# A change to a kernel

A Trainium2 kernel in raw Bass. Each change is traced through the code before it is run; then its result is given, and at the end why.

## The inputs

From the reference program:

~~~python
D_MODEL = 1024
BATCH = 1
SEQ = 256
DEPTH = 2
GRID_W = 64
CTX_LEN = 256
D_MIX = D_MODEL
GROUP_W = D_MIX // 4
GLA_HEADS = 4
GLA_DV = GROUP_W // GLA_HEADS
GLA_DK = GLA_DV // 2
GLA_QK_W = GLA_HEADS * GLA_DK
GLA_GATE_RANK = 16
GLA_GATE_NORM = 16.0
GLA_CHUNK = 64
CONF_WIDTH = 31
SC_WIDTH = 3
POOL_WINDOWS = (2, 4, 8, 16)
POOL_GROUPS = 4
POOL_GW = GROUP_W // POOL_GROUPS
N_GROUPS = 4
EXPERTS_PER_GROUP = 8
N_EXPERTS = N_GROUPS * EXPERTS_PER_GROUP
TOP_K_INNER = 2
D_EXPERT = D_MODEL // 2
MOE_BLOCK = 256
NORM_EPS = 1e-6
IN_SPLITS = (GLA_QK_W, GLA_QK_W, GROUP_W, GROUP_W, GLA_GATE_RANK, GLA_GATE_RANK,
             2 * GROUP_W, GROUP_W, GROUP_W, GROUP_W, GROUP_W)
N_IN = 2 * GLA_QK_W + 2 * GLA_GATE_RANK + 8 * GROUP_W
kernel_name = 'hybrid_parallel_group_flow_block'
_drawn_inputs = setup_inputs
def setup_inputs(seed: int = 0) -> dict:
    key = jax.random.key(seed)
    keys = iter(jax.random.split(key, 32))
    def rnd(shape, scale):
        return jax.random.normal(next(keys), shape, jnp.float32) * scale
    L, D = DEPTH, D_MODEL
    return {
        'x': rnd((BATCH, SEQ, D), 1.0),
        'c': rnd((BATCH, D), 1.0),
        'ctx': rnd((BATCH, CTX_LEN, D), 1.0),
        'c_ctx': rnd((D,), 1.0),
        'w_mod': rnd((L, D, 6 * D), 0.5 * D ** -0.5),
        'b_mod': rnd((L, 6 * D), 0.02),
        'g_norm1': 1.0 + rnd((L, D), 0.05),
        'g_norm2': 1.0 + rnd((L, D), 0.05),
        'w_in': rnd((L, D, N_IN), D ** -0.5),
        'gla_w_gate_f': rnd((L, GLA_GATE_RANK, GLA_QK_W), GLA_GATE_RANK ** -0.5),
        'gla_b_gate_f': rnd((L, GLA_QK_W), 0.1),
        'gla_w_gate_b': rnd((L, GLA_GATE_RANK, GLA_QK_W), GLA_GATE_RANK ** -0.5),
        'gla_b_gate_b': rnd((L, GLA_QK_W), 0.1),
        'gla_g_out': 1.0 + rnd((L, GROUP_W), 0.05),
        'conf_w_dw': rnd((L, CONF_WIDTH, GROUP_W), CONF_WIDTH ** -0.5),
        'conf_b_dw': rnd((L, GROUP_W), 0.02),
        'conf_ln_g': 1.0 + rnd((L, GROUP_W), 0.05),
        'conf_ln_b': rnd((L, GROUP_W), 0.02),
        'sc_w_dw': rnd((L, SC_WIDTH, GROUP_W), SC_WIDTH ** -0.5),
        'pool_w': rnd((L, POOL_GROUPS, POOL_GW, POOL_GW), POOL_GW ** -0.5),
        'pool_scale': 1.0 + rnd((L, GROUP_W), 0.1),
        'w_out': rnd((L, D_MIX, D), D_MIX ** -0.5),
        'router_w_group': rnd((L, D, N_GROUPS), D ** -0.5),
        'router_b_group': rnd((L, N_GROUPS), 0.01),
        'router_w_expert': rnd((L, D, N_EXPERTS), D ** -0.5),
        'router_b_expert': rnd((L, N_EXPERTS), 0.01),
        'expert_w_in': rnd((L, N_EXPERTS, D, 2 * D_EXPERT), D ** -0.5),
        'expert_w_out': rnd((L, N_EXPERTS, D_EXPERT, D), D_EXPERT ** -0.5),
        'g_final': 1.0 + rnd((D,), 0.05),
    }
def setup_inputs(seed=0):
    import zlib
    import numpy as np
    out = dict(_drawn_inputs(seed))
    spreads = {}
    factors = {'c_ctx': 2.983,
     'gla_w_gate_f': 2.752,
     'gla_b_gate_f': 5.475,
     'gla_w_gate_b': 3.403,
     'gla_b_gate_b': 8.0,
     'gla_g_out': 5.184,
     'conf_b_dw': 5.134,
     'conf_ln_g': 5.796,
     'conf_ln_b': 21.34,
     'router_b_group': 14.404,
     'router_b_expert': 21.91,
     'pool_scale': 3.177}
    for name, (base, spread) in spreads.items():
        noise = np.random.default_rng([zlib.crc32(name.encode()), seed]).standard_normal(out[name].shape)
        drawn = base * np.exp(spread * noise) if base else spread * noise
        out[name] = jnp.asarray(drawn.astype(out[name].dtype))
    for name, factor in factors.items():
        out[name] = (out[name] * factor).astype(out[name].dtype)
    return out
~~~

## The kernel

This version passes the check below. Parts that the changes do not touch are left out, as marked.

~~~python
import numpy as np
from contextlib import ExitStack
import concourse.bass as bass
from concourse import mybir
ALU = mybir.AluOpType
ACT = mybir.ActivationFunctionType
F32 = mybir.dt.float32
BF16 = mybir.dt.bfloat16
I32 = mybir.dt.int32
U32 = mybir.dt.uint32
AX_X = mybir.AxisListType.X
P = 128
D = 1024
KT = D // P
DEPTH = 2
SEQ = 256
CTX = 256
XT_TILES = SEQ // P
TILES = (SEQ + CTX) // P
GRID_W = 64
ROWS = SEQ // GRID_W
# ... lines 22 to 27 left out
GATE_NORM = 16.0
# ... lines 29 to 34 left out
NG = 4
EPG = 8
NE = NG * EPG
# ... lines 38 to 45 left out
V_CB, V_LG, V_LB, V_SC, V_PS = CONF_K, CONF_K + 1, CONF_K + 2, CONF_K + 3, CONF_K + 3 + SC_K
# ... lines 47 to 50 left out
PADW = 8
PX = GRID_W + 2 * PADW
POOL_X = ROWS * PX
# ... lines 54 to 58 left out
    at = 0
# ... lines 60 to 66 left out
CONST_N = _const_layout()
# ... lines 68 to 110 left out
def gla_steps(l):
    nt = layer_tiles(l)
    last = nt - 1
    steps = [("scores", 0), ("scores", 1), ("pre", 0, 0), ("pre", 0, 1), ("o", 0), ("mod", 10), ("mod", 11)]
    for t in range(1, nt):
        if t + 1 < nt:
            steps.append(("scores", t + 1))
        steps.append(("o", t))
        if t == 1:
            steps.append(("modT", 5))
# ... lines 121 to 134 stand in the diff
    for name, *args in gla_steps(l):
        if name == "scores":
# ... lines 137 to 142 stand in the diff
            jobs.append(((name, *args), readers[name]))
    return jobs
def psum_jobs(l, opened=False):
    nt = layer_tiles(l)
    jobs = []
    norms = [(("norm", 0, k), "AD"[k % 2]) for k in range(KT)]
# ... lines 149 to 155 stand in the diff
    jobs += [(("vec",), "D")]
# ... lines 157 to 166 left out
    jobs += [(("mod", 8), "A"), (("mod", 9), "A")]
# ... lines 168 to 180 stand in the diff
class PsumJobs:
    def __init__(self, jobs):
        self.keys = [k for k, _ in jobs]
        self.readers = [c for _, c in jobs]
        self.at = {k: i for i, k in enumerate(self.keys)}
# ... lines 186 to 192 left out
        self.last = {}
        self.where = {}
        self.next = 0
    def lay_out(self, order):
        held = {b: -1 for b in range(8)}
        for key in order:
# ... lines 199 to 205 left out
        self.where = {}
    def add(self, key, slot):
        self.count[slot] += 16
        self.where[key] = (slot, self.count[slot])
def stream(l):
    keys = [(l, "win", n) for n in (0, 1, 2, 4, 3)] + [(l, "mod", 4), (l, "mod", 5)]
    if l == 0:
        keys = [(0, "mod", 0)] + keys[0:1] + [(0, "mod", n) for n in (1, 2, 3)] + keys[1:]
    keys += [(l, "wout", 0)] * (l == 0) + [(l, "mod", 6), (l, "mod", 7)] + [(l, "wout", 0)] * (l > 0)
    keys += [(l, "mod", 8), (l, "mod", 9), (l, "wout", 1), (l, "mod", 10), (l, "mod", 11)]
    if l + 1 < DEPTH:
        keys += [(l + 1, "mod", n) for n in range(4)]
    return keys
# ... lines 219 to 225 left out
def build(nc, t_in, out):
    ctx = ExitStack()
    with ctx:
        def sb(name, shape, dt=F32):
            return ctx.enter_context(nc.sbuf_tensor(name, shape, dt))
        def sem(name):
            return ctx.enter_context(nc.semaphore(name))
        SLOT = 4 * D
        ring = sb("ring", [P, 6 * SLOT])
        X = sb("resid", [P, TILES, D])
# ... lines 236 to 241 left out
        cst = sb("cst", [P, CONST_N])
# ... lines 243 to 249 left out
        wrt = sb("wrt", [P, KT, NE + NG])
# ... lines 251 to 254 left out
        modv = sb("modv", [P, 2, 2, 2, KT])
# ... lines 256 to 267 left out
        banks = ctx.enter_context(nc.psum_tensor("bank", [P, 8, 512], F32))
        PS = [banks[:, i, :] for i in range(8)]
        hd = nc.dram_tensor("h_rows", [4 * TILES * P, QTR], F32, kind="Internal").ap()
        gd = nc.dram_tensor("gate_rows", [2 * 2 * DEPTH, D], F32, kind="Internal").ap()
        def const(name, parts=P):
            a, n = CONST_COLS[name]
            return cst[0:parts, a:a + n]
# ... lines 275 to 277 left out
        def bc(ap, axis, n):
            v = ap.unsqueeze(axis)
            shape = list(v.shape)
            shape[axis] = n
            return v.broadcast_to(shape)
        ident = const("ident")
        ones = const("ones")
        slot = [ring[:, s * SLOT:(s + 1) * SLOT] for s in range(6)] + [states[:, :], work[:, 6144 - SLOT:], actT[:, :]]
        aT = actT[:, :].rearrange("p (k t) -> p k t", k=KT)
        bg_rows = actT[0:3 * KT * DEPTH, 0:P]
        xn = work[:, 0:4096].rearrange("p (t d) -> p t d", t=TILES)
# ... lines 289 to 299 left out
        S = states[:, :].rearrange("p (i c n) -> p i c n", i=2, c=NCH)
# ... lines 301 to 303 left out
        htok = states[:, 0:4096].rearrange("p (t d) -> p t d", t=TILES)
# ... lines 305 to 320 left out
        sm = Small()
        ss = sm(TILES)
        rstd = sm(TILES)
        sso = sm(TILES * HEADS)
        ro = sm(TILES * HEADS)
# ... lines 326 to 332 stand in the diff
        pos = sm(2 * TILES).rearrange("p (j t) -> p j t", j=2)
        cnt = sm(17)
# ... lines 335 to 341 left out
        lgT = work[:, 3072:3584]
# ... lines 343 to 347 left out
        made, read_a, read_d = sem("made"), sem("read_a"), sem("read_d")
        slot_ready = [sem(f"slot_ready{s}") for s in range(9)]
        s_c = sem("conditions_loaded")
        s_cst = sem("constants_loaded")
# ... lines 352 to 365 left out
        s_modv = sem("modulation_ready")
        s_gvec = sem("gate_columns_ready")
        s_ss = sem("squares_summed")
        s_rstd = sem("rstd_ready")
        s_so, s_ro = sem("o_squares_summed"), sem("o_rstd")
        s_xn = sem("normed")
# ... lines 372 to 379 left out
        s_qbd = sem("q_by_heads")
# ... lines 381 to 386 stand in the diff
        s_M = sem("choices_ready")
# ... lines 388 to 396 left out
        b_idx, b_xs, b_t1, b_xeT, b_hid, b_raw, b_t2, b_sil, b_hT, b_out, b_ye, b_sel, b_scA, b_scB, b_evA, b_evB = [
            [sem(f"b_{n}{l}") for l in range(DEPTH)] for n in b_names]
# ... lines 399 to 407 left out
        jobs = PsumJobs([j for l in range(DEPTH) for j in psum_jobs(l)])
        jobs.lay_out([k for l in range(DEPTH) for k, _ in psum_jobs(l, opened=True)])
        chunks = Ring()
# ... lines 411 to 417 left out
        LAYER_T = [layer_tiles(l) for l in range(DEPTH)]
        def take(eng, l, *key):
            i = jobs.at[(l,) + key]
            eng.wait_ge(made, i + 1)
            return PS[jobs.where[(l,) + key]]
        def done(ins, who, l, *key):
            i = jobs.at[(l,) + key]
            jobs.taken[who].append(i)
            assert jobs.taken[who] == sorted(jobs.taken[who]) and jobs.upto[i][who] == len(jobs.taken[who]), key
            return ins.then_inc(read_a if who == "A" else read_d, 1)
        def got(eng, who, l, *key):
            eng.wait_ge(read_a if who == "A" else read_d, jobs.upto[jobs.at[(l,) + key]][who])
# ... lines 430 to 436 left out
        def norm_base(l, n):
            return sum(TILES + LAYER_T[i] for i in range(l)) + TILES * n
        wmod = [t_in["w_mod"][l].rearrange("(p k) n -> p k n", k=KT) for l in range(DEPTH)]
        win = [t_in["w_in"][l].rearrange("(k p) n -> p k n", k=KT) for l in range(DEPTH)]
        wout = [t_in["w_out"][l].rearrange("(k p) n -> p k n", p=P) for l in range(DEPTH)]
# ... lines 442 to 457 left out
        def route(dve, link, tt, ts, stt, quarter, first_tokens, l, nt):
            N = nt * P
# ... lines 460 to 470 stand in the diff
            link(red(gm, lg, ALU.max))
# ... lines 472 to 475 left out
            link(red(cm, c4, ALU.max))
# ... lines 477 to 484 stand in the diff
                link(stt(t2, t1, 0.0, rev32, ALU.is_ge, ALU.mult))
# ... lines 486 to 518 left out
                done(dve.tensor_copy(xtab[0:1, 3 * PLACES:3 * PLACES + 1], bank[0:1, 2 * NE:2 * NE + 1]), "D", l, "blocks")
# ... lines 520 to 522 left out
                done(dve.tensor_copy(ahead_of[0:NE, :], bank[0:NE, 0:2]), "D", l, "blocks")
# ... lines 524 to 544 left out
            for j in range(2):
# ... lines 546 to 554 stand in the diff
            if not more:
                bank = take(dve, l, "lists")
                done(dve.tensor_copy(xrow[0:1, 0:3 * PLACES + 2], bank[0:1, 0:3 * PLACES + 2]), "D", l, "lists")
# ... lines 558 to 574 left out
            ts(gtab[:, 0:MAX_BLOCKS], f0, const("qrow"), None, ALU.add).then_inc(s_tab, 1)
# ... lines 576 to 581 stand in the diff
# ... lines 582 to 590 left out
        def load_modulation(eng, l):
            b = t_in["b_mod"][l].rearrange("(i p k) -> p i k", p=P, k=KT)
            eng.dma_start(bmod[:, :, :], b).then_inc(s_mpar, 16)
            eng.dma_start(gnorm[:, :], t_in["g_norm2"][l].rearrange("(p k) -> p k", k=KT)).then_inc(s_mpar, 16)
# ... lines 595 to 624 left out
        def _(sp):
# ... lines 626 to 629 left out
            for l in range(DEPTH):
# ... lines 631 to 665 left out
                def expert_chunk(e, c, s):
# ... lines 667 to 672 left out
                    sp.dma_start(dst, src).then_inc(slot_ready[s], 16)
                if l + 1 < DEPTH:
                    ahead = (0, 1), (0, 0), (0, 2), (2, 1), (1, 0), (2, 0), (2, 2), (1, 1), (1, 2)
                else:
# ... lines 677 to 709 stand in the diff
                with sp.Fori(1, NE // 3 if l + 1 < DEPTH else turns_in_all(sp)) as turn:
# ... lines 711 to 715 left out
            for t in range(XT_TILES):
                sp.wait_ge(s_fin, t + 1)
                sp.dma_start(out[0, t * P:(t + 1) * P, :], X[:, t, :]).then_inc(s_out, 16)
            sp.wait_ge(s_out, 16 * XT_TILES)
# ... lines 720 to 722 left out
            def link(ins):
                steps[0] += 1
                ins.then_inc(s_pool, 1)
                pool.wait_ge(s_pool, steps[0])
# ... lines 727 to 846 left out
        def _(act):
            steps = [0]
            def link(ins):
                steps[0] += 1
                ins.then_inc(s_act, 1)
                act.wait_ge(s_act, steps[0])
            def copy(o, i, func=ACT.Copy, **kw):
                return act.activation(o, i, func, **kw)
            act.dma_start(cst[:, 0:INV], t_in["consts"][:, 0:INV]).then_inc(s_cst, 16)
# ... lines 856 to 862 left out
# ... lines 863 to 868 stand in the diff
                rows = msb[:, :].rearrange("p (k q) -> p k q", k=KT)[:, :, 64 * (n % 2):64 * (n % 2 + 1)]
                done(copy(rows, bank[:, :].rearrange("p (q k) -> p k q", k=KT)), "A", l, "mod", n)
            def quarter_rows(l, q, name):
                half = slice(512 * (q % 2), 512 * (q % 2 + 1))
                done(copy(msb[:, half], take(act, l, name, q)), "A", l, name, q)
            def root_of_squares(l, n, t):
                if n == 1:
                    act.wait_ge(s_res, sum(LAYER_T[:l]) + t + 1)
                elif l and t < LAYER_T[l - 1]:
                    act.wait_ge(s_comb, 2 * l - 1 + (t // 2 if LAYER_T[l - 1] == TILES else t))
                    act.wait_ge(s_gend, l)
# ... lines 880 to 902 stand in the diff
                vs = 2 if l < DEPTH - 1 else 1
# ... lines 904 to 915 stand in the diff
                            part = aT[:, 2 * q, 256 * v:256 * v + 256]
                            ins = copy(part, part, ACT.Identity, bias=modv[:, 0, 0, v, 2 * q:2 * q + 1],
                                       scale=modv[:, 0, 1, v, 2 * q:2 * q + 1])
# ... lines 919 to 925 stand in the diff
# ... lines 926 to 991 left out
                def squares(t):
                    bank = take(act, l, "o", t)
                    sq = ex[:, t % 2, 0:2, :].rearrange("p t c -> p (t c)")
                    if t >= 2:
                        act.wait_ge(s_y, sum(LAYER_T[:l]) + t - 1)
                    done(copy(sq, bank[:, 0:256], ACT.Square), "A", l, "o", t)
                    act.wait_ge(s_so, n_y + t + 1)
# ... lines 999 to 1015 stand in the diff
                    for h in range(2):
                        bank = take(act, l, "htok", t, h)
                        done(copy(htok[:, t, 512 * h:512 * (h + 1)], bank[:, :]), "A", l, "htok", t, h)
# ... lines 1019 to 1026 stand in the diff
                copy(rr[3][:, 0:nt], rr[2][:, 0:nt], ACT.Exp).then_inc(s_eg, 1)
# ... lines 1028 to 1030 left out
                for b in range(2):
                    bank = take(act, l, "first", b)
                    copy(xg[:, b, :], bank[:, 0:QTR]).then_inc(s_xg, 1)
# ... lines 1034 to 1036 left out
                with act.Fori(0, count) as k:
                    act.wait_ge(b_hid[l], k + 1)
                    copy(raw, PS[1][:, 0:256]).then_inc(b_raw[l], 1)
                    act.wait_ge(b_t2[l], k + 1)
# ... lines 1041 to 1047 stand in the diff
            tr = pe.transpose
            freed = {"A": 0, "D": 0}
            def clear(l, *key):
                p = jobs.last[(l,) + key]
                if p >= 0:
                    for c in jobs.readers[p]:
                        if jobs.upto[p][c] > freed[c]:
                            freed[c] = jobs.upto[p][c]
                            pe.wait_ge(read_a if c == "A" else read_d, freed[c])
                return PS[jobs.where[(l,) + key]]
            def open_(l, *key):
                i = jobs.at[(l,) + key]
                assert i == jobs.next, (key, jobs.keys[jobs.next])
                jobs.next += 1
                return clear(l, *key)
# ... lines 1063 to 1071 left out
            def mod_product(l, n, name="mod"):
                w = chunk(l + (name == "next"), "mod", n)
                bank = open_(l, name, n)
                for k in range(KT):
                    g = 32 * (k % 4)
                    ins = mm(bank[g:g + 32, :], csil[:, k, :], w[:, k, :], start=k < 4, stop=k >= 4)
                ins.then_inc(made, 1)
            def mod_T(l, i, name="mod"):
                got(pe, "A", l, name, 2 * i + 1)
                for h in range(2):
                    bank = open_(l, name + "T", i, h)
# ... lines 1083 to 1100 stand in the diff
                def quarter_T(q):
                    got(pe, "A", 0, "mod", q)
                    bank = open_(0, "modT", q)
                    for j in range(4):
# ... lines 1105 to 1114 stand in the diff
                        if key == ("cgate", 0):
# ... lines 1116 to 1118 left out
                    return ins.then_inc(made, 1)
# ... lines 1120 to 1134 stand in the diff
                                         start=k == 0, stop=k == KT - 1, skip_group_check=True)
# ... lines 1136 to 1282 left out
                def product(bank, t, h, ks):
                    wa, wb = chunk(l, "wout", 0), chunk(l, "wout", 1)
                    for k in ks:
                        w = wa if k >= 4 else wb
                        ins = mm(bank[:, :], branch[k][:, t * P:(t + 1) * P], w[:, k % 4, 512 * h:512 * h + 512],
                                 start=k == 4, stop=k == 1, skip_group_check=True)
                    return ins
                def project_local(t, h):
# ... lines 1291 to 1315 stand in the diff
                for t in range(nt):
# ... lines 1317 to 1319 left out
                for t in range(nt):
                    for h in range(2):
                        bank = open_(l, "htok", t, h)
# ... lines 1323 to 1330 stand in the diff
                for t in range(nt):
# ... lines 1332 to 1474 left out
        def _(dve):
# ... lines 1476 to 1480 left out
            def link(ins):
                dve.wait_ge(s_dve, step(ins))
# ... lines 1483 to 1485 left out
            def invert_rms(l, n, t):
                dve.wait_ge(s_ss, norm_base(l, n) + t + 1)
                dve.reciprocal(rstd[:, t:t + 1], rstd[:, t:t + 1]).then_inc(s_rstd, 1)
# ... lines 1489 to 1493 left out
                ins.then_inc(then, 1)
# ... lines 1495 to 1502 stand in the diff
                stt(modv[:, 0, 1, :, ks], modv[:, 0, 1, :, ks], 1.0, bc(first_bg[:, l, 2, ks], 1, 2), ALU.add,
                    ALU.mult).then_inc(s_quarter, 1)
                dve.wait_ge(s_quarter, 4 * l + q + 1)
            def shift_scale(l, i):
                for h in range(2):
                    bank = take(dve, l, "modT", i, h)
                    rows = bank[:, :].rearrange("p (k g c) -> p c k g", k=4, g=4)[:, 0:2, :, :]
                    done(dve.tensor_reduce(mt[:, :, 4 * h:4 * h + 4], rows, AX_X, ALU.add), "D", l, "modT", i, h)
# ... lines 1511 to 1517 left out
                else:
# ... lines 1519 to 1532 stand in the diff
                    for o in [0] + [s * a for a in range(1, c + 1) for s in (-1, 1)]:
# ... lines 1534 to 1567 left out
            for l in range(DEPTH):
# ... lines 1569 to 1577 left out
                for t in range(TILES):
                    invert_rms(l, 0, t)
# ... lines 1580 to 1587 stand in the diff
                            k = 2 * q + 1
# ... lines 1589 to 1597 stand in the diff
                    ins = tt(glu[:, m, 0:N], bank[:, 0:N], sg[:, m, 0:N], ALU.mult)
# ... lines 1599 to 1687 left out
                def rows(t):
# ... lines 1689 to 1697 left out
                    dve.tensor_reduce(so, sq, AX_X, ALU.add).then_inc(s_so, 1)
# ... lines 1699 to 1704 left out
                    tt(g, sq.rearrange("p h v -> p (h v)"), g, ALU.mult).then_inc(s_y, 1)
# ... lines 1706 to 1715 stand in the diff
                    ins = tt(tmp, bank[:, :], gates[:, t // XT_TILES, c], ALU.mult)
# ... lines 1717 to 1720 left out
                        ins.then_inc(s_res, 1)
# ... lines 1722 to 1734 stand in the diff
                route(dve, link, tt, ts, stt, quarter, lambda: tokens(0), l, nt)
                whole = nt == XT_TILES
                def turn(k):
                    if not whole:
                        dve.wait_ge(b_scA[l], k + 1)
# ... lines 1740 to 1781 left out
def kernel(**inputs):
# ... lines 1783 to 1787 left out
    arrays, args = {}, {}
# ... lines 1789 to 1791 left out
        args[name] = nc.dram_tensor(f"in_{name}", a.shape, _mybir.dt.from_np(a.dtype), kind="ExternalInput").ap()
    arrays["in_consts"] = constants()
    args["consts"] = nc.dram_tensor("in_consts", (P, CONST_N), F32, kind="ExternalInput").ap()
# ... lines 1795 to 1798 left out
~~~

## The check

Each version is built for the chip and then run in the instruction-level simulator with its race detector on. The run must end, and the outputs must be finite and agree with the reference within bounds. A version can fail by a data race, a semaphore race, a deadlock, NaN or inf, wrong values, a read of memory that it has not written, or a refusal by the build. The simulator fills memory that was never written with NaN and refuses most reads of bytes that still belong to an earlier tile. The race detector takes semaphore waits and drains, with what follows from them, as order. Queue order serves between TensorE's matmuls and transposes, except in the row-tile case below; on another engine it does not order a compute instruction's write after an earlier compute instruction's read, whatever the distance. It also counts as data races, when nothing orders them, two engines on one PSUM bank and 32-partition quadrant, reads included; two matmuls from different row tiles of one tiling mode into one bank and quadrant; and two Pool instructions in which different Q7 cores both read or both write the same 16 partitions, the cores being counted from each operand's start partition. A wait on an engine's compute instruction covers its earlier compute instructions. Most reads of SBUF or PSUM bytes last written under another tensor's name are refused, padding included.

## Change 1, to the kernel above

~~~diff
--- before.py
+++ after.py
@@ -121,14 +121,20 @@
         if t == 3:
             steps.append(("nextT", 0))
         steps += [("ty", t - 1), ("pre", t, 0)]
-        if t == last:
-            steps.append(("ty", t))
-        steps += [("pre", t, 1), ("out", t - 1, 0), ("out", t - 1, 1)]
+        outs = [("out", t - 1, 0), ("out", t - 1, 1)]
+        if t < last:
+            steps += [("pre", t, 1)] + outs
+        elif nt == XT_TILES:
+            steps += outs + [("rms", 0), ("ty", t), ("pre", t, 1), ("turn", 0), ("modu", 0)]
+        else:
+            steps += [("rms", 0), ("rms", 1), ("ty", t), ("pre", t, 1), ("turn", 0), ("modu", 0)] + outs + [("rms", 2)]
         if t == 2:
             steps += [("next", 0), ("next", 1)]
-    return steps + [("out", last, 0), ("out", last, 1)]
+    return steps + [("out", last, 0), ("out", last, 1), ("rms", last)]
 def turned_jobs(name, i):
     return [((name, i, 0), "D"), ((name, i, 1), "D")]
+def half_jobs(half):
+    return [(("norm", 1, half, j), "AD") for j in range(KT // 2)]
 def scan_jobs(l, opened):
     readers = {"mod": "A", "next": "A", "o": "AD", "ty": "A", "out": "D", "pre": "D"}
     jobs = []
@@ -137,6 +143,10 @@
             jobs += [(("score", args[0], 0), "D"), (("score", args[0], 1), "D")]
         elif name in ("modT", "nextT"):
             jobs += turned_jobs(name, args[0])
+        elif name == "turn":
+            jobs += half_jobs(args[0])
+        elif name in ("rms", "modu"):
+            continue
         elif name == "pre" and opened:
             jobs.append((("out", *args), "D"))
         elif name != "pre" and not (name == "out" and opened):
@@ -149,7 +159,8 @@
     gated = [(("cgate", 0), "A"), (("ca", 0), "D"), (("cgate", 1), "A"), (("ca", 1), "D")]
     if l == 0:
         quarters = [[(("mod", q), "A"), (("modT", q), "D")] for q in range(4)]
-        jobs += [(("bg",), "D")] + norms + quarters[0] + gated * opened
+        jobs += [(("bg",), "D")] + norms[0:KT - 1] * opened + quarters[0][0:1] + norms[0:KT - 1] * (not opened)
+        jobs += quarters[0][1:] + norms[KT - 1:] + gated * opened
         jobs += quarters[1] + quarters[2] + quarters[3] + gated * (not opened)
     else:
         jobs += norms + gated
@@ -168,13 +179,12 @@
     jobs += [(("tq", 0), "A"), (("tk", 0), "A")] + turned_jobs("modT", 4) + [(("tq", 1), "A"), (("tk", 1), "A")]
     jobs += [(("kv", t, par), "D") for t in (2, 3, 0, 1) for par in range(2)]
     jobs += scan_jobs(l, opened)
-    jobs += [(("norm", 1, k), "AD"[k % 2]) for k in range(KT)]
-    jobs += [(("router",), "A"), (("routerT",), "D")]
-    jobs += [(("htok", t, h), "A") for t in range(nt) for h in range(2)]
     more = l + 1 < DEPTH
-    jobs += [(("next", 2), "A")] * more + [(("cnt",), "D"), (("pos",), "D"), (("blocks",), "D")]
+    jobs += [(("router",), "A")] * opened + [(("next", 2), "A")] * more + half_jobs(1) + [(("router",), "A")] * (not opened)
+    jobs += [(("routerT",), "D")] + [(("htok", t, h), "A") for t in range(nt) for h in range(2)]
+    jobs += [(("cnt",), "D"), (("pos",), "D"), (("blocks",), "D")]
     jobs += [(("next", 3), "A")] * more + [(("first", 0), ""), (("first", 1), "")]
-    jobs += (turned_jobs("nextT", 1) if more else [(("lists",), "D")]) + [(("tables",), "D")]
+    jobs += ([(k, "") for k, _ in turned_jobs("nextT", 1)] if more else [(("lists",), "D")]) + [(("tables",), "D")]
     return [((l,) + k, c) for k, c in jobs]
 BANK_OF = {("blocks",): 1, ("next", 3): 2, ("first", 0): 4, ("first", 1): 5, ("nextT", 1, 0): 6, ("nextT", 1, 1): 7,
            ("lists",): 2,           ("tables",): 3}
@@ -326,7 +336,6 @@
         warm = sm(1)
         dec = sm(2 * NCH).rearrange("p (i c) -> p i c", i=2)
         mt = sm(2 * KT).rearrange("p (v k) -> p v k", v=2)
-        logit = sm(TILES * (NE + NG)).rearrange("p (t n) -> p t n", t=TILES)
         r4 = [sm(TILES * NG).rearrange("p (t n) -> p t n", t=TILES) for _ in range(4)]
         rr = [sm(TILES) for _ in range(8)]
         wt = sm(2 * TILES).rearrange("p (j t) -> p j t", j=2)
@@ -381,6 +390,7 @@
         s_both = sem("masked_scores_of_both_directions")
         s_y = sem("gla_rows_ready")
         s_res = sem("residual_added")
+        s_pre = sem("last_local_projection_made")
         s_ddh = sem("exp_input_ready")
         s_eg = sem("group_exp_ready")
         s_hd = sem("h_rows_stored")
@@ -460,11 +470,8 @@
             red = lambda o, i, op: dve.tensor_reduce(o, i, AX_X, op)
             small_t = lambda z: z[:, 0:nt]
             big_t = lambda z: z[:, 0:nt, :]
-            bank = take(dve, l, "routerT")
-            ins = dve.tensor_copy(big_t(logit), bank[:, 0:nt * (NE + NG)].rearrange("p (t n) -> p t n", t=nt))
-            done(ins, "D", l, "routerT")
-            got(dve, "D", l, "routerT")
-            lg, le = big_t(logit)[:, :, NE:], big_t(logit)[:, :, 0:NE]
+            logit = take(dve, l, "routerT")[:, 0:nt * (NE + NG)].rearrange("p (t n) -> p t n", t=nt)
+            lg, le = logit[:, :, NE:], logit[:, :, 0:NE]
             gm, cm, dv, e2, den, pg, v1, v2 = [small_t(z) for z in rr]
             d4, e4, c4, o4 = [big_t(z) for z in r4]
             rev4, rev32 = bc(const("rev4"), 1, nt), bc(const("rev32"), 1, nt)
@@ -477,8 +484,9 @@
             link(tt(o4, c4, bc(cm, 2, NG), ALU.is_equal))
             link(ts(o4, o4, 1.0, BIG, ALU.subtract, ALU.mult))
             lm, t1, t2, oh1, oh2, M = [big_t(z) for z in l32]
-            link(tt(lm.rearrange("p t (g e) -> p t g e", g=NG), le.rearrange("p t (g e) -> p t g e", g=NG),
-                    bc(o4, 3, EPG), ALU.add))
+            done(tt(lm.rearrange("p t (g e) -> p t g e", g=NG), le.rearrange("p t (g e) -> p t g e", g=NG),
+                    bc(o4, 3, EPG), ALU.add), "D", l, "routerT")
+            got(dve, "D", l, "routerT")
             for top, (v, oh) in enumerate(((v1, oh1), (v2, oh2))):
                 link(red(v, lm, ALU.max))
                 link(tt(t1, lm, bc(v, 2, NE), ALU.subtract))
@@ -546,9 +554,6 @@
                 n = slice(j * nt, (j + 1) * nt)
                 ins = tt(rows2[:, n, 1, :], inblk[:, n, :], bc(wt[:, j, 0:nt], 2, MAX_BLOCKS), ALU.mult)
             ins.then_inc(s_oneh, 1)
-            if l + 1 < DEPTH:
-                for h in range(2):
-                    quarter(l + 1, 2 + h, l, "nextT", 1, h)
             first_tokens()
             first_at, count_at, expert_at = [slice(PLACES * i, PLACES * (i + 1)) for i in range(3)]
             in_all, turns = slice(3 * PLACES, 3 * PLACES + 1), slice(3 * PLACES + 1, 3 * PLACES + 2)
@@ -576,6 +581,9 @@
             ts(tabt[:, :], bank[:, 0:MAX_BLOCKS], -1.0, None, ALU.add)
             ins = dve.tensor_copy(tabw[:, :], bank[:, MAX_BLOCKS:2 * MAX_BLOCKS])
             done(ins, "D", l, "tables")
+            if l + 1 < DEPTH:
+                for h in range(2):
+                    quarter(l + 1, 2 + h, l, "nextT", 1, h)
         def blocks_before(eng, at):
             return eng.value_load(xtab[0:1, bass.ds(at, 1)], min_val=1, max_val=MAX_BLOCKS)
         def blocks_in_all(eng):
@@ -677,33 +685,33 @@
                     ahead = (0, 0), (2, 0), (0, 1), (0, 2), (2, 1), (2, 2), (1, 0), (1, 1), (1, 2)
                 for e, c in ahead:
                     s = expert_slot(e, c)
-                    if s < 4:
-                        key = [k for k in stream(l) if chunks.where[k][0] == s][-1]
+                    key = [k for k in stream(l) if chunks.where[k][0] == s][-1] if s < 4 else None
+                    if s == 5 or key == (l, "wout", 0):
+                        sp.wait_ge(s_pre, l + 1)
+                    elif s < 4:
                         sp.wait_ge(made, jobs.at[last_use(key)] + 1)
                     elif s == 4:
                         sp.wait_ge(made, jobs.at[(l, "o", LAYER_T[l] - 1)] + 1)
-                    elif s < 6:
-                        sp.wait_ge(made, jobs.at[(l, "out", LAYER_T[l] - 1, 1)] + 1)
                     elif s == 8:
                         sp.wait_ge(made, jobs.at[(l, "htok", LAYER_T[l] - 1, 1)] + 1)
                     elif s == 6:
+                        got(sp, "D", l, "routerT")
+                        if l + 1 < DEPTH:
+                            load_modulation(sp, l + 1)
+                            load_params(sp, l + 1)
                         sp.wait_ge(s_hd, 16 * sum(LAYER_T[:l + 1]))
                         sp.wait_ge(made, jobs.at[(l, "first", 1)] + 1)
                     else:
                         sp.wait_ge(made, jobs.at[(l, "tables")] + 1)
                         sp.wait_ge(s_tab, l + 1)
                     expert_chunk(e, c, s)
-                got(sp, "D", l, "routerT")
-                if l + 1 < DEPTH:
-                    load_modulation(sp, l + 1)
-                    load_params(sp, l + 1)
-                else:
+                if l + 1 == DEPTH:
                     sp.dma_start(gfin, t_in["g_final"].rearrange("(o d) -> o d", o=1).broadcast_to([P, D])).then_inc(s_gf, 16)
                 def refill(at, j):
                     gone = blocks_before(sp, at - 2)
                     e = at if l + 1 < DEPTH else expert_at(sp, at)
                     for c in range(3):
-                        sp.wait_ge(b_out[l] if c == 2 else b_hid[l], gone + 0)
+                        sp.wait_ge((b_scA, b_hid, b_out)[c][l], gone + 0)
                         sp.sem_inc(s_paced, 1)
                         expert_chunk(e, c, expert_slot(j, c))
                 sp.wait_ge(s_xt, l + 1)
@@ -863,6 +871,8 @@
             act.wait_ge(s_c, 32)
             for v in range(2):
                 act.activation(csil[:, :, v], craw[:, v, :], ACT.Silu).then_inc(s_csil, 1)
+            act.wait_ge(s_cst, 16)
+            act.activation(warm, const("eps"), ACT.Sqrt)
             load_modulation(act, 0)
             def mod_rows(l, n):
                 bank = take(act, l, "mod", n)
@@ -880,23 +890,32 @@
                 scratch = xn[:, t, :] if n else work[:, 4096 + 1024 * (t % 2):5120 + 1024 * (t % 2)]
                 link(act.activation(scratch, X[:, t, :], ACT.Square, accum_out=ss[:, t:t + 1]))
                 copy(rstd[:, t:t + 1], ss[:, t:t + 1], ACT.Sqrt, bias=const("eps"), scale=1.0 / D).then_inc(s_ss, 1)
-            def norm(l, n, tiles):
+            def norm(l, tiles):
                 for t in range(tiles):
-                    if l == n == 0 and t % XT_TILES == 0:
+                    if l == 0 and t % XT_TILES == 0:
                         act.wait_ge(s_in[t // XT_TILES], 16)
-                    root_of_squares(l, n, t)
-                    if n == 1:
-                        act.wait_ge(s_rstd, norm_base(l, n) + t + 1)
-                        act.activation(xn[:, t, :], X[:, t, :], ACT.Copy,
-                                       scale=rstd[:, t:t + 1]).then_inc(s_xn, 1)
-            def modulate(l, n, tiles):
+                    root_of_squares(l, 0, t)
+            def second_norm(l, t):
+                root_of_squares(l, 1, t)
+                act.wait_ge(s_rstd, norm_base(l, 1) + t + 1)
+                act.activation(xn[:, t, :], X[:, t, :], ACT.Copy, scale=rstd[:, t:t + 1]).then_inc(s_xn, 1)
+            def modulate(l):
                 for k in range(0, KT, 2):
-                    bank = take(act, l, "norm", n, k)
-                    for v in range(2 if tiles == TILES else 1):
+                    bank = take(act, l, "norm", 0, k)
+                    for v in range(2):
                         ins = act.activation(aT[:, k, 256 * v:256 * v + 256], bank[:, 256 * v:256 * v + 256],
-                                             ACT.Identity, bias=modv[:, n, 0, v, k:k + 1],
-                                             scale=modv[:, n, 1, v, k:k + 1])
-                    done(ins, "A", l, "norm", n, k)
+                                             ACT.Identity, bias=modv[:, 0, 0, v, k:k + 1],
+                                             scale=modv[:, 0, 1, v, k:k + 1])
+                    done(ins, "A", l, "norm", 0, k)
+            def modulate_half(l, half):
+                act.wait_ge(s_modv, l + 1)
+                W = LAYER_T[l] * P // 2
+                v = half if W == 2 * P else 0
+                for k in range(0, KT, 2):
+                    bank = take(act, l, "norm", 1, half, k // 2)
+                    ins = act.activation(aT[:, k, W * half:W * (half + 1)], bank[:, 0:W], ACT.Identity,
+                                         bias=modv[:, 1, 0, v, k:k + 1], scale=modv[:, 1, 1, v, k:k + 1])
+                    done(ins, "A", l, "norm", 1, half, k // 2)
             for l in range(DEPTH):
                 nt = LAYER_T[l]
                 N = nt * P
@@ -904,12 +923,14 @@
                 n_y = sum(LAYER_T[:l])
                 if l == 0:
                     act.wait_ge(s_cst, 16)
-                norm(l, 0, TILES)
+                norm(l, TILES)
                 if l == 0:
+                    quarter_rows(0, 0, "mod")
                     for k in range(0, KT, 2):
                         done(copy(aT[:, k, :], take(act, 0, "norm", 0, k)), "A", 0, "norm", 0, k)
                     for q in range(4):
-                        quarter_rows(0, q, "mod")
+                        if q:
+                            quarter_rows(0, q, "mod")
                         got(act, "A", 0, "norm", 0, 2 * q)
                         act.wait_ge(s_quarter, q + 1)
                         for v in range(2):
@@ -919,7 +940,7 @@
                         ins.then_inc(s_even, 1)
                 else:
                     act.wait_ge(s_quarter, 8)
-                    modulate(l, 0, TILES)
+                    modulate(l)
                 for m in range(2):
                     bank = take(act, l, "cgate", m)
                     done(copy(sg[:, m, 0:N], bank[:, 0:N], ACT.Sigmoid), "A", l, "cgate", m)
@@ -999,17 +1020,19 @@
                     so = sso[:, HEADS * t:HEADS * (t + 1)]
                     copy(so, so, ACT.Sqrt, bias=const("eps"), scale=1.0 / DV).then_inc(s_ro, 1)
                 stages = {"o": squares, "ty": rows_T, "mod": lambda n: mod_rows(l, n),
-                          "next": lambda q: quarter_rows(l, q, "next")}
+                          "next": lambda q: quarter_rows(l, q, "next"),
+                          "rms": lambda t: second_norm(l, t), "modu": lambda half: modulate_half(l, half)}
                 for k in gla_steps(l):
                     if k[0] in stages:
                         stages[k[0]](k[1])
-                norm(l, 1, nt)
-                act.wait_ge(s_modv, l + 1)
-                modulate(l, 1, nt)
+                if l + 1 < DEPTH:
+                    quarter_rows(l, 2, "next")
+                modulate_half(l, 1)
                 bank = take(act, l, "router")
                 for g in range(2):
                     rows = slice(64 * g, 64 * g + NE + NG)
-                    ins = copy(lgT[0:NE + NG, N // 2 * g:N // 2 * (g + 1)], bank[rows, 0:N // 2], ACT.Identity,
+                    ins = copy(lgT[0:NE + NG, 0:N].rearrange("p (u g i) -> p g u i", g=2, i=P)[:, g, :, :],
+                               bank[rows, 0:N // 2].rearrange("p (u i) -> p u i", i=P), ACT.Identity,
                                bias=rbias[rows, :])
                 done(ins, "A", l, "router")
                 for t in range(nt):
@@ -1019,8 +1042,6 @@
                     got(act, "A", l, "htok", t, 1)
                     dst = hd[4 * P * t:4 * P * (t + 1), :].rearrange("(p h) n -> p (h n)", h=4)
                     act.dma_start(dst, htok[:, t, :]).then_inc(s_hd, 16)
-                if l + 1 < DEPTH:
-                    quarter_rows(l, 2, "next")
                 act.wait_ge(s_ddh, 2 * l + 1)
                 copy(r4[1][:, 0:nt, :], r4[0][:, 0:nt, :], ACT.Exp).then_inc(s_eg, 1)
                 act.wait_ge(s_ddh, 2 * l + 2)
@@ -1041,7 +1062,7 @@
                     gate_T = PS[2][:, 0:256].rearrange("p (i n) -> p i n", i=2)[:, :, 0:2 * BLK]
                     copy(sil, gate_T, ACT.Silu).then_inc(b_sil[l], 1)
                 act.activation(warm, const("eps"), ACT.Sqrt)
-            norm(DEPTH, 0, XT_TILES)
+            norm(DEPTH, XT_TILES)
         @block.tensor
         def _(pe):
             mm = pe.matmul
@@ -1083,18 +1104,44 @@
                     for k in range(4):
                         ins = tr(bank[:, k * P:(k + 1) * P], msb[:, (4 * h + k) * P:(4 * h + k + 1) * P], ident)
                     ins.then_inc(made, 1)
-            def norm_T(l, n, tiles):
-                for t in range(tiles):
-                    pe.wait_ge(s_xn, norm_base(l, n) + t + 1)
+            def norm_T(l):
+                for t in range(TILES):
+                    pe.wait_ge(s_xn, norm_base(l, 0) + t + 1)
                     for k in range(KT):
-                        bank = PS[jobs.where[(l, "norm", n, k)]] if t else open_(l, "norm", n, k)
-                        if n:
-                            v = xn[:, t, :].rearrange("p (q k) -> p k q", k=KT)[:, k, :]
-                        else:
-                            v = xn[:, t, k * P:(k + 1) * P]
-                        ins = tr(bank[:, t * P:(t + 1) * P], v, ident)
-                        if t == tiles - 1:
+                        bank = PS[jobs.where[(l, "norm", 0, k)]] if t else open_(l, "norm", 0, k)
+                        ins = tr(bank[:, t * P:(t + 1) * P], xn[:, t, k * P:(k + 1) * P], ident)
+                        if t == TILES - 1:
                             ins.then_inc(made, 1)
+            def in_order(*key):
+                assert jobs.at[key] == jobs.next, key
+                jobs.next += 1
+                return PS[jobs.where[key]]
+            def half_T(l, half):
+                per = LAYER_T[l] // 2
+                for i in range(per):
+                    t = per * half + i
+                    pe.wait_ge(s_xn, norm_base(l, 1) + t + 1)
+                    for j in range(KT // 2):
+                        if i == 0:
+                            clear(l, "norm", 1, half, j)
+                        bank = PS[jobs.where[(l, "norm", 1, half, j)]]
+                        for kk in range(2):
+                            v = xn[:, t, :].rearrange("p (q k) -> p k q", k=KT)[:, 2 * j + kk, :]
+                            a = (kk * per + i) * P
+                            ins = tr(bank[:, a:a + P], v, ident)
+                        if i == per - 1:
+                            in_order(l, "norm", 1, half, j)
+                            ins.then_inc(made, 1)
+            def router_half(l, half):
+                per = LAYER_T[l] // 2
+                bank = PS[jobs.where[(l, "router")]]
+                for k in range(KT):
+                    got(pe, "AD"[k % 2], l, "norm", 1, half, k // 2)
+                    for t in range(per * half, per * (half + 1)):
+                        g, u = 64 * (t % 2), P * (t // 2)
+                        ins = mm(bank[g:g + NE + NG, u:u + P], wrt[:, k, :], aT[:, k, t * P:(t + 1) * P], start=k == 0,
+                                 stop=k == KT - 1, skip_group_check=True)
+                return ins
             for l in range(DEPTH):
                 nt = LAYER_T[l]
                 N = nt * P
@@ -1105,10 +1152,31 @@
                         a = 512 * (q % 2) + j * P
                         ins = tr(bank[:, j * P:(j + 1) * P], msb[:, a:a + P], ident)
                     ins.then_inc(made, 1)
-                norm_T(l, 0, TILES)
                 if l == 0:
-                    mod_product(0, 0)
+                    def turned(t, k):
+                        return tr(PS[jobs.where[(0, "norm", 0, k)]][:, t * P:(t + 1) * P], xn[:, t, k * P:(k + 1) * P],
+                                  ident)
+                    for t in range(TILES):
+                        pe.wait_ge(s_xn, t + 1)
+                        if t == TILES - 1:
+                            mod_product(0, 0)
+                        for k in range(KT - 1):
+                            if t == 0:
+                                clear(0, "norm", 0, k)
+                            ins = turned(t, k)
+                            if t == TILES - 1:
+                                in_order(0, "norm", 0, k)
+                                ins.then_inc(made, 1)
                     quarter_T(0)
+                    open_(0, "norm", 0, KT - 1)
+                    for t in range(TILES):
+                        ins = turned(t, KT - 1)
+                    ins.then_inc(made, 1)
+                    bank = clear(0, "cgate", 0)
+                    for _ in range(3):
+                        mm(bank[:, :], ident, cst[:, 0:512], start=True, stop=True)
+                else:
+                    norm_T(l)
                 def channels(w, m, *key):
                     bank = open_(l, *key)
                     for k in range(KT):
@@ -1120,15 +1188,14 @@
                 w = chunk(l, "win", 0)
                 if l == 0:
                     gated = [(2, ("cgate", 0)), (0, ("ca", 0)), (3, ("cgate", 1)), (1, ("ca", 1))]
-                    for a, key in gated:
+                    for a, key in gated[1:]:
                         clear(0, *key)
                     for q in range(4):
                         if q == 2:
                             pe.wait_ge(s_win0, 16)
                         for i, (a, key) in enumerate(gated):
                             if q == 3:
-                                assert jobs.at[(0,) + key] == jobs.next
-                                jobs.next += 1
+                                in_order(0, *key)
                             for k in (2 * q, 2 * q + 1):
                                 pe.wait_ge(s_odd if k % 2 else s_even, q + 1)
                                 ins = mm(PS[jobs.where[(0,) + key]][:, :], w[:, k, a * P:(a + 1) * P], aT[:, k, :],
@@ -1291,25 +1358,26 @@
                     if t == h == 0:
                         got(pe, "D", l, "pm", 1)
                         pe.wait_ge(s_yc, 2 * (l + 1))
-                    product(clear(l, "out", t, h), t, h, (4, 5, 6, 7, 2, 3))
+                    ins = product(clear(l, "out", t, h), t, h, (4, 5, 6, 7, 2, 3))
+                    if t == nt - 1 and h:
+                        ins.then_inc(s_pre, 1)
                 def project_scan(t, h):
                     got(pe, "A", l, "ty", t)
-                    i = jobs.at[(l, "out", t, h)]
-                    assert i == jobs.next
-                    jobs.next += 1
-                    product(PS[jobs.where[(l, "out", t, h)]], t, h, (0, 1)).then_inc(made, 1)
+                    product(in_order(l, "out", t, h), t, h, (0, 1)).then_inc(made, 1)
                 stages = {"scores": scores, "o": outputs, "ty": rows_T, "out": project_scan, "pre": project_local,
                           "mod": lambda n: mod_product(l, n), "modT": lambda i: mod_T(l, i),
-                          "next": lambda n: mod_product(l, n, "next"), "nextT": lambda i: mod_T(l, i, "next")}
+                          "next": lambda n: mod_product(l, n, "next"), "nextT": lambda i: mod_T(l, i, "next"),
+                          "turn": lambda half: half_T(l, half)}
                 for name, *args in gla_steps(l):
-                    stages[name](*args)
-                norm_T(l, 1, nt)
-                bank = open_(l, "router")
-                for k in range(KT):
-                    got(pe, "AD"[k % 2], l, "norm", 1, k)
-                    for g in range(2):
-                        ins = mm(bank[64 * g:64 * g + NE + NG, 0:N // 2], wrt[:, k, :],
-                                 aT[:, k, N // 2 * g:N // 2 * (g + 1)], start=k == 0, stop=k == KT - 1)
+                    if name in stages:
+                        stages[name](*args)
+                clear(l, "router")
+                router_half(l, 0)
+                if l + 1 < DEPTH:
+                    mod_product(l, 2, "next")
+                half_T(l, 1)
+                ins = router_half(l, 1)
+                in_order(l, "router")
                 ins.then_inc(made, 1)
                 got(pe, "A", l, "router")
                 bank = open_(l, "routerT")
@@ -1323,8 +1391,6 @@
                         for k in range(4):
                             ins = tr(bank[:, k * P:(k + 1) * P], aT[:, 4 * h + k, t * P:(t + 1) * P], ident)
                         ins.then_inc(made, 1)
-                if l + 1 < DEPTH:
-                    mod_product(l, 2, "next")
                 pe.wait_ge(s_M, l + 1)
                 M = l32[5]
                 bank = open_(l, "cnt")
@@ -1495,8 +1561,12 @@
             def quarter(l, q, at, *key):
                 half = mt[:, :, 4 * (q % 2):4 * (q % 2) + 4]
                 rows = take(dve, at, *key)[:, :].rearrange("p (j g c) -> p c j g", j=4, g=4)[:, 0:2, :, :]
-                done(dve.tensor_reduce(half, rows, AX_X, ALU.add), "D", at, *key)
-                got(dve, "D", at, *key)
+                ins = dve.tensor_reduce(half, rows, AX_X, ALU.add)
+                if "D" in jobs.readers[jobs.at[(at,) + key]]:
+                    done(ins, "D", at, *key)
+                    got(dve, "D", at, *key)
+                else:
+                    link(ins)
                 ks = slice(2 * q, 2 * q + 2)
                 link(tt(modv[:, 0, :, :, ks], half.rearrange("p v (i k) -> p i v k", i=2),
                         bc(first_bg[:, l, 0:2, ks], 2, 2), ALU.add))
@@ -1519,14 +1589,23 @@
                     link(tt(mt, mt, b, ALU.add))
                     stt(modv[:, 1, 1, :, :], mt, 1.0, bc(gnorm[:, :], 1, 2), ALU.add,
                         ALU.mult).then_inc(s_modv, 1)
-            def modulate(l, n, tiles):
+            def modulate(l):
                 for k in range(1, KT, 2):
-                    bank = take(dve, l, "norm", n, k)
-                    for v in range(2 if tiles == TILES else 1):
+                    bank = take(dve, l, "norm", 0, k)
+                    for v in range(2):
                         c = slice(256 * v, 256 * v + 256)
-                        ins = ts(aT[:, k, c], bank[:, c], modv[:, n, 1, v, k:k + 1], modv[:, n, 0, v, k:k + 1],
+                        ins = ts(aT[:, k, c], bank[:, c], modv[:, 0, 1, v, k:k + 1], modv[:, 0, 0, v, k:k + 1],
                                  ALU.mult, ALU.add)
-                    done(ins, "D", l, "norm", n, k)
+                    done(ins, "D", l, "norm", 0, k)
+            def modulate_half(l, half):
+                dve.wait_ge(s_modv, l + 1)
+                W = LAYER_T[l] * P // 2
+                v = half if W == 2 * P else 0
+                for k in range(1, KT, 2):
+                    bank = take(dve, l, "norm", 1, half, k // 2)
+                    ins = ts(aT[:, k, W * half:W * (half + 1)], bank[:, W:2 * W], modv[:, 1, 1, v, k:k + 1],
+                             modv[:, 1, 0, v, k:k + 1], ALU.mult, ALU.add)
+                    done(ins, "D", l, "norm", 1, half, k // 2)
             def taps(dst, src, m, row, width, both, bias):
                 c = width // 2
                 def part(kind):
@@ -1580,8 +1659,10 @@
                     dve.wait_ge(s_rstd, norm_base(l, 0) + t + 1)
                     ts(xn[:, t, :], X[:, t, :], rstd[:, t:t + 1], None, ALU.mult).then_inc(s_xn, 1)
                 if l == 0:
-                    for k in range(1, KT, 2):
+                    def plain(k):
                         done(dve.tensor_copy(aT[:, k, :], take(dve, 0, "norm", 0, k)), "D", 0, "norm", 0, k)
+                    for k in (1, 3, 5):
+                        plain(k)
                     for q in range(4):
                         quarter(0, q, 0, "modT", q)
                         for v in range(2):
@@ -1589,9 +1670,11 @@
                             part = aT[:, k, 256 * v:256 * v + 256]
                             ins = ts(part, part, modv[:, 0, 1, v, k:k + 1], modv[:, 0, 0, v, k:k + 1], ALU.mult, ALU.add)
                         ins.then_inc(s_odd, 1)
+                        if q == 0:
+                            plain(KT - 1)
                 else:
                     dve.wait_ge(s_quarter, 8)
-                    modulate(l, 0, TILES)
+                    modulate(l)
                 for m in range(2):
                     bank = take(dve, l, "ca", m)
                     got(dve, "A", l, "cgate", m)
@@ -1706,10 +1789,6 @@
                 def residual(t, h):
                     if t == h == 0:
                         dve.wait_ge(s_gb, 16 * (l + 1))
-                    elif t == nt - 1 and h:
-                        invert_rms(l, 1, t - 1)
-                    elif t and t == nt - 2:
-                        invert_rms(l, 1, h)
                     bank = take(dve, l, "out", t, h)
                     tmp = ex[:, 2 + h, :, :].rearrange("p t c -> p (t c)")
                     c = slice(512 * h, 512 * h + 512)
@@ -1722,13 +1801,12 @@
                 def turned_next(i):
                     for h in range(2):
                         quarter(l + 1, 2 * i + h, l, "nextT", i, h)
-                order = [k for k in gla_steps(l) if k[0] in ("o", "out", "modT", "nextT")]
-                stages = {"o": rows, "out": residual, "modT": lambda i: shift_scale(l, i), "nextT": turned_next}
-                for name, *args in order:
-                    stages[name](*args)
-                invert_rms(l, 1, nt - 1)
-                dve.wait_ge(s_modv, l + 1)
-                modulate(l, 1, nt)
+                stages = {"o": rows, "out": residual, "modT": lambda i: shift_scale(l, i), "nextT": turned_next,
+                          "rms": lambda t: invert_rms(l, 1, t), "modu": lambda half: modulate_half(l, half)}
+                for name, *args in gla_steps(l):
+                    if name in stages:
+                        stages[name](*args)
+                modulate_half(l, 1)
                 def tokens(k):
                     dve.wait_ge(b_t1[l], k + 2)
                     dve.tensor_copy(xeT, PS[0][:, 0:256].rearrange("p (i n) -> p i n", i=2)).then_inc(b_xeT[l], 1)
~~~

### Trace

1. Hunks in order.
- `gla_steps`: adds steps "rms", "turn", "modu", and moves "ty", "pre" and "out" around the last tile. `half_jobs` adds PSUM jobs `("norm", 1, half, j)` with readers "AD".
- `scan_jobs` and `psum_jobs`: layer 0 puts `mod 0` among the norms and norm 7 after `modT 0`. `next 2` and the router move, and `nextT 1` loses its reader.
- Buffers: `logit` in SBUF is dropped and becomes a PSUM view. Semaphore `s_pre` is new.
- Route: the routerT bank is held until the `lm` add, and the `nextT 1` quarters come after the tables.
- SP: slot waits use `s_pre`, `b_scA` and the routerT count.
- ACT: sqrt warm-up, `second_norm`, `modulate_half`, `quarter_rows` moved, and `lgT` written by a rearranged view.
- PE: `half_T`, `router_half`, the interleaved layer 0 norm and three filler matmuls.
- DVE: `modulate_half`, `plain(7)` later, and "rms" as steps.

2. Layer 0 opening. Does the job order agree with the issue order? The list for opened=False is bg, mod 0, norm 0..6, modT 0, norm 7. PE at t=3 calls `mod_product(0, 0)`, then `in_order` for k=0..6, then `quarter_T(0)`, then `open_` of norm 7. The orders match. ACT finishes mod 0 and then norms 0, 2, 4, 6. DVE finishes norms 1, 3, 5, then modT 0, then norm 7 through `if q == 0: plain(KT - 1)`. Both match the assertion in `done`. Seven norm banks plus mod 0 fill eight. modT 0 and norm 7 then need freed banks, and ACT's copies of mod 0 and of the first norm need only products already issued. No cycle shows.

3. The step list for layer 0 (nt=4). At t=3 it yields o 3, nextT 0, ty 2, pre 3 0, rms 0, rms 1, ty 3, pre 3 1, turn 0, modu 0, out 2 0, out 2 1, rms 2, then out 3 0, out 3 1, rms 3. Does rms 0 wait for a residual that comes later? `root_of_squares` waits for `s_res` of t+1, so 1 and 2 for the first two tiles. Those come from out 0 (done at t=1) and out 1 (done at t=2), both earlier. For rms 2 the residual is out 2, just before it. In layer 1 (nt=2), out 0 comes before rms 0. This closes.

4. `half_T` indices. With nt=4, per=2 and W=256. For kk=0 the columns are i*128, so 0..255. For kk=1 they are (2+i)*128, so 256..511. ACT reads `bank[:, 0:W]` for even k, and DVE reads `bank[:, W:2 * W]` for odd k, with bank index k // 2. In layer 1, per=1 and W=128 give 0..127 and 128..255. The values and the `v` choice (half when W is 256, else 0) are right. `in_order` runs only at the last i, in j order, so `made` counts correctly.

5. Who reads each of these banks, and when? A bank now holds both k=2j and k=2j+1. On ACT:
`bank = take(act, l, "norm", 1, half, k // 2)` followed by `ins = act.activation(aT[:, k, W * half:W * (half + 1)], bank[:, 0:W], ...)`.
On DVE:
`bank = take(dve, l, "norm", 1, half, k // 2)` followed by `ins = ts(aT[:, k, ...], bank[:, W:2 * W], ...)`.
The printed `take` does only `eng.wait_ge(made, i + 1)`. Is there an order between the two readers? Take half 0, j=0. ACT uses k=0 and waits for `s_modv` >= 1 and for made of job `("norm", 1, 0, 0)`. DVE uses k=1 and waits for the same two values. Both operands cover all 128 partitions of the same bank.

6. Could an earlier or later wait supply the order? Before modu 0, DVE does its `invert_rms` for tiles 0 and 1. ACT consumes `s_rstd` of those and then writes `xn`, on which PE waits before the transposes. These edges all come before `made`. After it, ACT issues its read at once, and so does DVE. `done` raises `read_a` or `read_d` only on completion, and neither engine has a `got` for the other. PE's `got(pe, "AD"[k % 2], ...)` makes only PE wait. The DVE loop over `ca` shows a cross wait of the needed kind, `got(dve, "A", l, "cgate", m)`; `modulate_half` has none. The suspicion stands.

7. Does it count, both being reads in disjoint columns? The check names two engines on one bank and 32-partition quadrant, reads included. The Trainium skill's PSUM page says the same of the silicon: a ScalarE read with a VectorE read in one bank and quadrant raises the collision, also at disjoint columns. The old jobs used `"AD"[k % 2]`, one reader per bank, so the old pairing never had this. The same pattern repeats for j=1..3, for half 1 and in layer 1.

8. Router. For t=0 and 1, g is 0 and 64 with u=0. For t=2 and 3, u=128. The start matmul of t=2 clears the bits of quadrants 0 and 1 in the bank after t=0 has completed its group; the page on PSUM says only bits are cleared, not data. The sums stay. The view `(u g i)` at fixed g writes tile 2u+g, which agrees with g = t % 2.

9. Job order after the scan: next 2, half 1, router, routerT, htok. PE issues router_half 0, next 2, half_T 1, router_half 1, then `in_order` of router. ACT takes next 2 before half 1. This matches. The routerT release is now on the `lm` add, followed by `got(dve, "D", l, "routerT")`. That add has one PSUM input, which is legal.

10. Filler matmuls read `cst[:, 0:512]` after `clear(0, "cgate", 0)`. The value of INV is left out. Their bank is overwritten by the start matmul of q=0 in queue order, all on the full array. `nextT 1` without a reader relies on a later order before the expert loop touches banks 6 and 7; those lines are left out. Whether `work` 0:2048 is idle when `xn` tiles 0 and 1 are written early is also left out.

11. Ranking. The shared bank in step 5 is met in layer 0 at the first half, with printed lines on both engines and no edge on any schedule; both engines are released by the same `made` value. Steps 2, 3 and 9 show no earlier build refusal or deadlock. The points in step 10 are only possible ones. The forecast is a data race: ACT and DVE reading one PSUM bank in `modulate_half`.

Verdict before the run: it fails with a data race (chance of passing: 4 in 100).

### Result

The version failed with a data race.

~~~text
PsumBankConflict: PSUM bank conflict (core 0): Activation READ(bank) and the earlier DVE READ(bank) both use PSUM bank 3, partitions 0-31, and nothing orders them: the earlier instruction is DVE instruction #263 and engine Activation is only synchronized with DVE instructions through #262.
Prior Instruction I-4814 : DVE TensorScalarPtr wait:S[made]>=103 out=[dt.float32@actT_set+512:[[4096, 128], [1, 256]]] in=[dt.float32@bank_set+1792:[[4096, 128], [1, 256]], dt.float32@modv_set+49:[[64, 128], [1, 1]], dt.float32@modv_set+33:[[64, 128], [1, 1]]] op0=AluOpType.mult reverse0=False op1=AluOpType.add reverse1=False apply_transpose=False is_tensor_scalar_addr=False is_scalar_tensor_tensor=False is_tensor_tensor_scan=False negate_second_output=False  update:S[read_d]++1
Current Instruction I-1166 : ACT Activation wait:S[made]>=103 out=[dt.float32@actT_set:[[4096, 128], [1, 256]]] in=[dt.float32@bank_set+1536:[[4096, 128], [1, 256]], dt.float32@modv_set+32:[[64, 128], [1, 1]], dt.float32@modv_set+48:[[64, 128], [1, 1]], 0] func=ActivationFunctionType.Identity  update:S[read_a]++1
~~~

## Trying a fix

Step 5 of the trace found it. I-1166 is ACT's `bank[:, 0:W]` and I-4814 is DVE's `bank[:, W:2 * W]`, both released by `made` >= 103 on bank 3; ACT knows DVE only through #262. One reader must wait for the other; DVE's wait on ACT's `done` serves both halves and layers.

~~~diff
--- before.py
+++ after.py
@@ -1604,4 +1604,5 @@
                 for k in range(1, KT, 2):
                     bank = take(dve, l, "norm", 1, half, k // 2)
+                    got(dve, "A", l, "norm", 1, half, k // 2)
                     ins = ts(aT[:, k, W * half:W * (half + 1)], bank[:, W:2 * W], modv[:, 1, 1, v, k:k + 1],
                              modv[:, 1, 0, v, k:k + 1], ALU.mult, ALU.add)
~~~

DVE now reads each shared bank only after ACT's `done` on it, and `clear` already waits for both readers before reuse. ACT's half needs only `made`, `s_modv` and the earlier `s_rstd`, all supplied before DVE reaches its new wait, so no cycle is seen. No count changes. The risk is a second fault that this stop hid: the early `xn` tiles, `nextT 1` without a reader, or the refill's `b_scA`, which rest partly on left-out lines. Chance of passing: 68 in 100.

The patched version passed the check.

The run confirms the added `got` and that no later fault stops this version in the simulator; the patched version was not run on a chip. The patch cures the fault. It gives up DVE reading a bank while ACT still reads it, though the two may work on different banks. "ACT's half needs only `made`, `s_modv` and the earlier `s_rstd`" leaves out the `s_res` that `second_norm` waits for and, before half 1, `quarter_rows(l, 2, "next")`; DVE adds those residuals before its new wait and the `made` count comes earlier, so no cycle follows. No other place to mend shows.

## Why change 1 failed

The rule is in the check and on the Trainium skill's PSUM page: two engines in one bank and 32-partition quadrant conflict, reads and disjoint columns included. Before the change, each of these banks held one k and had one reader, `"AD"[k % 2]`, so no order between the readers was needed. A chip is exposed too: that page measured a ScalarE read with a VectorE read raising `PSUM_COLLISION`, mostly with wrong data, when they overlap. This kernel on a chip: not run.

The trace in hindsight. Steps 5 to 7 decided it and hold: the shared bank, the missing edge and the rule that reads count. The message confirms step 11's place, layer 0 and the first half, since both operands are 256 wide and the outputs start at `actT_set` and 512 beyond it, k=0 and k=1. Step 10 left open the filler matmuls, `nextT 1` without a reader and the early `xn` writes, and steps 2 and 10 rested in part on unprinted lines. The patched version keeps all of those lines and passes, so the simulator accepts them; for a chip they remain not run.

To carry over. When a change packs two slices into one PSUM bank while two engines used to take alternate slices, list the readers per bank and 32-partition quadrant again, and give each such quadrant of a bank one reading engine or an order between the two, even for reads of disjoint columns.
